# A change to a kernel

A Trainium2 kernel in raw Bass. Each change is traced through the code before it is run; then its result is given, and at the end why.

## The inputs

From the reference program:

~~~python
D_MODEL = 1024
BATCH = 1
SEQ = 512
DEPTH = 2
GRID_W = 64
CTX_LEN = 256
N_MIXERS = 4
HEAD_DIM = 64
ATTN_SCALE = HEAD_DIM ** -0.5
ROPE_THETA = 10000.0
NORM_EPS = 1e-6
Q_BLOCK = 128
N_MOD = 6
DA_HEADS = D_MODEL // (2 * HEAD_DIM)
NA_HEADS = D_MODEL // HEAD_DIM
NA_ROWS_MAX = 8
NA_COLS = 16
LRU_WIDTH = D_MODEL
LRU_BLOCK = 256
LRU_BLOCKS = LRU_WIDTH // LRU_BLOCK
LRU_CONV = 4
LRU_C = 8.0
GQA_Q_HEADS = D_MODEL // HEAD_DIM
GQA_KV_HEADS = GQA_Q_HEADS // 4
D_FF = 4 * D_MODEL
N_META = 16
BLOCK = 128
WINDOW = 128
RET_HEADS = 8
RET_QK_DIM = D_MODEL // 16
RET_V_DIM = D_MODEL // 8
ATT_Q_HEADS = 8
ATT_KV_HEADS = 2
ATT_GROUP = ATT_Q_HEADS // ATT_KV_HEADS
ATT_HEAD_DIM = D_MODEL // 16
ROPE_DIM = ATT_HEAD_DIM // 4
ROPE_THETA_2 = 500000.0
XPOS_THETA = 10000.0
D_FF_2 = 4 * D_MODEL
EPS = 1e-6
NEG_INF = -1e30
RET_QK = RET_HEADS * RET_QK_DIM
RET_V = RET_HEADS * RET_V_DIM
ATT_Q = ATT_Q_HEADS * ATT_HEAD_DIM
ATT_KV = ATT_KV_HEADS * ATT_HEAD_DIM
def setup_inputs(seed=0):
    out = dict(first_inputs(seed))
    for name, value in second_inputs(seed + 1).items():
        if name != "x":
            out[name + "_2"] = value
    return out
def setup_inputs(seed=0):
    import zlib
    import numpy as np
    out = dict(_drawn_inputs(seed))
    spreads = {}
    factors = {'norm1_g': 7.991,
     'a_q_norm_g': 8.0,
     'a_k_norm_g': 8.0,
     'a_lambda_q1': 4.96,
     'a_lambda_k1': 7.683,
     'a_lambda_q2': 4.882,
     'a_lambda_k2': 6.884,
     'a_subln_g': 3.7,
     'b_q_norm_g': 8.0,
     'b_k_norm_g': 8.0,
     'b_rpb': 23.563,
     'norm_mix_post_2': 7.536,
     'norm_ff_pre_2': 2.99,
     'norm_ff_post_2': 9.009,
     'attn_sink_2': 8.0}
    for name, (base, spread) in spreads.items():
        noise = np.random.default_rng([zlib.crc32(name.encode()), seed]).standard_normal(out[name].shape)
        drawn = base * np.exp(spread * noise) if base else spread * noise
        out[name] = jnp.asarray(drawn.astype(out[name].dtype))
    for name, factor in factors.items():
        out[name] = (out[name] * factor).astype(out[name].dtype)
    return out
~~~

## The kernel

This version passes the check below. Parts that the changes do not touch are left out, as marked.

~~~python
import itertools
from contextlib import ExitStack
import numpy as np
import concourse.bass as bass
from concourse import mybir
F32 = mybir.dt.float32
F32R = mybir.dt.float32r
ALU = mybir.AluOpType
ACT = mybir.ActivationFunctionType
AX = mybir.AxisListType.X
P = 128
D = 1024
KT = D // P
N_LAT, N_CTX, N_META = 512, 256, 16
N_ALL = N_LAT + N_CTX
N_HYB = N_META + N_LAT
HD = 64
SCALE = HD ** -0.5
EPS = 1e-6
GRID_W = 64
NEG = -1e30
# ... lines 22 to 26 left out
for _name, _n in (("c", 8), ("c_ctx", 8), ("norm1", 16), ("norm2", 16), ("b_mod", 96),
                  ("a_q", 1), ("a_k", 1), ("subln", 1), ("b_q", 1), ("b_k", 1),
                  ("mix_pre", 16), ("mix_post", 16), ("ff_pre", 16), ("ff_post", 16),
                  ("decay", 32), ("sink", 16)):
# ... lines 31 to 37 stand in the diff
        for s, (lo, hi) in enumerate(spans):
            odd = (hi - lo) % P
            for a, n in ([(lo, odd)] if odd else []) + [(a, P) for a in range(lo + odd, hi, P)]:
                self.tiles.append((s, a, n))
    def rows(self, span):
        return [(i, a, n) for i, (s, a, n) in enumerate(self.tiles) if s == span]
# ... lines 44 to 46 left out
    def then_inc(self, sem, value):
        return self
    def wait_ge(self, sem, value):
        return self
    def matmul(self, *a, **k):
        return self
    transpose = activation = tensor_tensor = tensor_scalar = scalar_tensor_tensor = matmul
    tensor_reduce = tensor_copy = reciprocal = memset = bn_stats = bn_aggr = dma_start = matmul
class Signals:
# ... lines 56 to 59 left out
    def tick(self, sem, *events, by=1):
        if sem not in self.sems:
            self.sems[sem] = self.new("s_" + sem)
        self.count[sem] = self.count.get(sem, 0) + by
        here = (self.sems[sem], self.count[sem])
        self.newest[sem.split("_")[0]] = here
        for event in events:
            self.place[event] = here
        return self.sems[sem], by
    def at(self, *event):
        return self.place.get(event, (None, 0))
# ... lines 71 to 76 left out
    def wait_ge(self, sem, value):
        if value > self.passed.get(id(sem), 0):
            self.passed[id(sem)] = value
            self.engine.wait_ge(sem, value)
# ... lines 81 to 93 left out
        self.reciprocal, self.memset = engine.reciprocal, engine.memset
# ... lines 95 to 106 left out
        self.pieces, self.due, self.share = [iter(p) for p in pieces], 0.0, total / calls
# ... lines 108 to 120 left out
def sweep(n, stages, fill):
    score, expo, turn_weights, values, scale_out, turn_out = stages
# ... lines 123 to 140 left out
def nothing(*i):
# ... lines 142 to 149 left out
def product_cost(tok, kt=KT):
    return sum(sum(cost_T(hi - lo, kt)) for lo, hi in tok.spans)
def program(nc, t):
    stack = ExitStack()
    with stack:
        base = nc.sbuf_base + (-nc.sbuf_base) % 64
        limit = nc.sbuf_top
        def sb(name, shape, dt, offset):
            size = int(np.prod(shape[1:])) * 4
            assert base + offset + size <= limit, (name, base + offset + size - limit)
            return nc.alloc_sbuf_tensor_at(name, shape, dt, offset=base + offset)
# ... lines 161 to 166 left out
        HB = KT * N_ALL * 4
# ... lines 168 to 170 left out
        o_lcl = o_scr + 6 * N_ALL * 4
# ... lines 172 to 175 left out
        X = sb("residual", [P, KT, N_META + N_ALL], F32, o_x)
        SCR = sb("scratch", [P, 6, N_ALL], F32, o_scr)
        con_at = [o_con]
        def con(name, cols):
            ap = sb(name, [P, cols], F32, con_at[0])
            con_at[0] += -(-cols * 4 // 32) * 32
            return ap
# ... lines 183 to 190 stand in the diff
        ROWS = con("mod_rows", 2 * P)[:, :]
        MOD = [con(f"mod{i}", 96) for i in range(2)]
        GS = con("gain_scale", 16)
        LOGD = con("log_decay", 32)
        LAMN = con("neg_lambda", 1)
# ... lines 196 to 200 left out
        HQ = con("query_scale", 2 * 48)
# ... lines 202 to 213 left out
        H_LO = sb("h_lo", [P, KT, N_ALL], F32R, o_h + HB)
        OT = sb("attn_out_T", [P, KT, N_ALL], F32, o_r)
        QK = [sb(f"qk{i}", [P, 4, N_ALL], F32, o_r + HB + i * 4 * N_ALL * 4) for i in range(2)]
        V = [sb(f"v{i}", [P, 6, 256], F32, o_r + HB + 8 * N_ALL * 4 + i * 6 * 256 * 4) for i in range(2)]
        HID = [sb(f"hidden_{n}", [P, KT, N_ALL], F32R, o_r + i * HB) for i, n in enumerate(("hi", "lo"))]
# ... lines 219 to 229 stand in the diff
        TAB = sb("hybrid_tables", [P, 4 * N_HYB + REL_W + 3 * P], F32, o_h + 2 * KT * HYB)
        OR = sb("retention_out_T", [P, KT, N_HYB], F32, o_r)
# ... lines 232 to 247 left out
        TMP = sb("hybrid_tmp", [P, 4, N_HYB], F32, o_lcl)
# ... lines 249 to 265 left out
        signals = Signals(lambda name: stack.enter_context(nc.semaphore(name)))
        tick, at, note = signals.tick, signals.at, signals.note
        OTHERS = ("pe", "act", "dve", "pool")
        ALL, LAT, HALVES = Tokens((0, N_LAT), (N_LAT, N_ALL)), Tokens((0, N_LAT)), Tokens((0, 256), (256, N_LAT))
        HYBRID, LATE = (Tokens((a, N_META + 256), (N_META + 256, N_HYB)) for a in (0, N_META))
        TURN = 3
# ... lines 272 to 278 stand in the diff
        def q_tokens(layer):
# ... lines 280 to 285 stand in the diff
            if qi == 4:
                return 0, N_META, [0], near_meta
# ... lines 288 to 319 left out
        def view_of(*job):
            return BANK[bank_of[job]]
        def tensor_program(e):
# ... lines 323 to 331 left out
            def take(*job):
                b = idle.pop(0)
                if holder[b] is not None:
                    e.wait_ge(*at("free", *holder[b]))
                holder[b] = job
                bank_of[job] = b
                return BANK[b]
            def close(*job):
                idle.append(bank_of[job])
# ... lines 341 to 498 left out
                def rows(k):
                    view = take("mod0", k)
                    e.wait_ge(*at("first", k))
                    e.wait_ge(*at("cs"))
                    for i in range(2):
                        for c in range(KT):
                            m = e.matmul(view[32 * (c % 4):32 * (c % 4) + 32, P * i:P * i + P], csp[:, c, :],
                                         FIRST[2 * k + i][:, c, :], start=(c < 4), stop=(c >= 4))
                    m.then_inc(*tick("pe_mod", ("modp0", k)))
                    return view
# ... lines 509 to 529 left out
            def project_heads(layer, g, w, ready):
# ... lines 531 to 550 left out
                before = None
                for hh in range(2):
                    for kind in range(2):
# ... lines 554 to 559 left out
                        before = (hh, kind)
# ... lines 561 to 583 left out
            def diff_units(g, fill):
                b = g % 2
                def score(i):
                    hh, qt = DIFF[i]
# ... lines 588 to 605 left out
                def expo(i):
                    for part in range(3 if DIFF[i][1] < 4 else 2):
                        close("s", 0, g, i, part)
                def turn_weights(i):
                    e.wait_ge(*at("w", 0, g, i))
                    for part, kts in enumerate((range(first_key(DIFF[i][1]) // P, 4), range(4, 6))):
                        if kts:
# ... lines 613 to 617 left out
                            m.then_inc(*tick("pe_turn", job))
                            close(*job)
                def values(i):
                    hh, qt = DIFF[i]
                    kts = range(first_key(qt) // P, 6)
                    view = take("o", 0, g, i)
                    e.wait_ge(*at("wt", 0, g, i))
                    e.wait_ge(*at("vd", 0, g, 2))
                    for k in kts:
                        m = e.matmul(view[:, 0:P], WT[:, P * k:P * k + P], V[b][:, k, P * hh:P * hh + P],
                                     start=(k == kts[0]), stop=(k == 5))
                    m.then_inc(*tick("pe_value", ("o", 0, g, i)))
                def turn_out(i):
                    close("o", 0, g, i)
                    view = take("ot", 0, g, i)
                    e.wait_ge(*at("out", 0, g, i))
                    e.transpose(view[:, 0:P], ON[i % 2], ident).then_inc(*tick("pe_value", ("ot", 0, g, i)))
                    close("ot", 0, g, i)
                sweep(len(DIFF), (score, expo, turn_weights, values, nothing, turn_out), fill)
                note("pe", "units", 0, g, "pe")
# ... lines 638 to 682 stand in the diff
                tok = q_tokens(layer)
                ready = normed(("n1", layer))
# ... lines 685 to 868 left out
                def turn_out(i):
                    pr, qi, sub = units[i]
                    _, nq, _, _ = geometry(qi)
                    if sub == 1:
                        view = take("ot", 2, layer, i)
                        e.wait_ge(*at("out", 2, layer, i))
                        e.transpose(view[:, 0:nq], AON[0:nq, qi, :], ident[0:nq, 0:nq]).then_inc(
                            *tick("pe_value", ("ot", 2, layer, i)))
                        close("ot", 2, layer, i)
# ... lines 878 to 914 left out
        def scalar_program(e):
# ... lines 916 to 994 left out
            def first_norm():
# ... lines 996 to 998 left out
                for k in range(KT):
                    if k > 2:
                        e.wait_ge(*at("sum", norm, k - 2))
                    to = SCR[:, 3 + k % 2, :] if k else SCR[:, 5, :]
# ... lines 1003 to 1022 left out
            def modulation(layer, m_from, m_to):
                for m0 in range(m_from, m_to, 2):
# ... lines 1025 to 1029 left out
                    e.activation(ROWS, view_of("mod", layer, m0)[:, 0:2 * P], ACT.Copy).then_inc(
                        *tick("act_mod", ("rows", layer, m0)))
                    yield 0.2
            def project_heads(layer, g, w):
# ... lines 1034 to 1036 left out
                before = False
                for hh in range(2):
                    for kind in range(2):
# ... lines 1040 to 1055 left out
                        before = True
                for part in range(3):
                    yield from product_N((w, 16 + 2 * g), 2)
                    job = ("v", layer, g, part)
# ... lines 1060 to 1067 stand in the diff
                for hh in range(2):
                    yield 2.0
            def diff_units(g, fill):
                b = g % 2
                def factor(i, j):
                    hh, qt = DIFF[i]
                    c = 48 * b + 8 * qt + 2 * hh + j
                    return HQ[:, c:c + 1]
                def expo(i):
                    e.wait_ge(*at("max", 0, g, i))
                    e.wait_ge(*(at("w", 0, g, i - 1) if i else at("w", 0, g - 1, 11)))
                    if DIFF[i][1] < 4:
                        for j in range(2):
                            job = ("s", 0, g, i, j)
                            e.activation(SCR[:, j, 0:N_LAT], view_of(*job), ACT.Exp, bias=small(i, 4 + j),
                                         scale=factor(i, j), accum_out=small(i, 6 + j)).then_inc(
                                *tick("act_attn", ("free", *job)))
                        job = ("s", 0, g, i, 2)
                        for j in range(2):
                            m = e.activation(SCR[:, j, N_LAT:N_ALL], view_of(*job)[:, 256 * j:256 * j + 256], ACT.Exp,
                                             bias=small(i, 4 + j), scale=factor(i, j), accum_out=small(i, 8 + j))
                        m.then_inc(*tick("act_attn", ("exp", 0, g, i), ("free", *job)))
                    else:
                        for j in range(2):
                            job = ("s", 0, g, i, j)
                            e.activation(SCR[:, j, N_LAT:N_ALL], view_of(*job)[:, 0:256], ACT.Exp, bias=small(i, 4 + j),
                                         scale=factor(i, j), accum_out=small(i, 6 + j)).then_inc(
                                *tick("act_attn", ("exp", 0, g, i), ("free", *job)))
                def turn_weights(i):
                    e.wait_ge(*(at("o", 0, g, i - 1) if i else at("o", 0, g - 1, 11)))
                    for part, (a, c) in enumerate(ALL.spans):
                        if a >= first_key(DIFF[i][1]):
                            job = ("t", 0, g, i, part)
                            e.wait_ge(*at(*job))
                            e.activation(WT[:, a:c], view_of(*job)[:, 0:c - a], ACT.Copy).then_inc(
                                *tick("act_attn", ("wt", 0, g, i), ("free", *job)))
                def values(i):
                    e.wait_ge(*at("o", 0, g, i))
                    e.wait_ge(*(at("rms", 0, g, i - 1) if i else at("rms", 0, g - 1, 11)))
                    e.activation(JUNK, view_of("o", 0, g, i)[:, 0:P], ACT.Square, accum_out=small(i, 14)).then_inc(
                        *tick("act_attn", ("rms", 0, g, i)))
                def turn_out(i):
                    hh, qt = DIFF[i]
                    k = 2 * g + hh
                    e.wait_ge(*at("ot", 0, g, i))
                    e.wait_ge(*at("subg"))
                    e.activation(OT[:, k, P * qt:P * qt + P], view_of("ot", 0, g, i)[:, 0:P], ACT.Copy,
                                 scale=SUBG[:, 0:1]).then_inc(
                        *tick("act_attn", ("free", "ot", 0, g, i), ("head", 0, k)))
                sweep(len(DIFF), (nothing, expo, turn_weights, values, nothing, turn_out), fill)
# ... lines 1118 to 1141 stand in the diff
                w, wo6, wo2 = (("a_w_qkv", "a_w_o6", "a_w_o2"), ("b_w_qkv", "b_w_o6", "b_w_o2"))[layer]
                tok = q_tokens(layer)
                run(project_heads(layer, 0, w))
                def head_split(k):
                    e.wait_ge(*at("projected", layer, 3, "pe"))
                    e.wait_ge(*at("head", layer, k))
                    e.activation(H_HI[:, k, 0:tok.n], OT[:, k, 0:tok.n], ACT.Copy).then_inc(
# ... lines 1149 to 1321 left out
                def expo(i):
                    _, nq, ts, _ = geometry(units[i][1])
                    n = 17 + P * len(ts)
                    e.wait_ge(*at("max", 2, layer, i))
                    if i >= 2:
                        e.wait_ge(*at("t", 2, layer, i - 2))
                    e.activation(P_[i % 2][0:nq, 0:n], S_[i % 2][0:nq, 0:n], ACT.Exp, bias=w_small(i, 0, nq),
                                 accum_out=w_small(i, 1, nq)).then_inc(*tick("act_attn", ("w", 2, layer, i)))
# ... lines 1330 to 1339 left out
                def turn_out(i):
                    pr, qi, sub = units[i]
                    q0, nq, _, _ = geometry(qi)
                    if sub == 1:
                        e.wait_ge(*at("ot", 2, layer, i))
                        e.activation(OA[:, pr, q0:q0 + nq], view_of("ot", 2, layer, i)[:, 0:nq], ACT.Copy).then_inc(
                            *tick("act_attn", ("free", "ot", 2, layer, i), ("oa", layer, pr)))
# ... lines 1347 to 1421 left out
        def vector_program(e):
# ... lines 1423 to 1629 left out
            def add_residual(layer, v, k, job, span, a, b, events, *earlier):
                e.wait_ge(*at("modd", layer, 47))
                e.wait_ge(*at(*earlier))
                e.wait_ge(*at("prod", *job, span))
                e.scalar_tensor_tensor(out=x_all(k, b)[:, a:b], in0=view_of(*job, span)[:, 0:b - a],
                                       scalar=mod(layer, v, k, stream(a)), in1=x_all(k, b)[:, a:b], op0=ALU.mult,
                                       op1=ALU.add).then_inc(*tick("dve_norm", *events, ("free", *job, span)))
            def project_heads(layer, g, w):
# ... lines 1638 to 1654 left out
                before = None
                for hh in range(2):
                    for kind in range(2):
# ... lines 1658 to 1661 left out
                        before = (hh, kind)
# ... lines 1663 to 1692 left out
            def diff_units(g, fill):
                b = g % 2
                def score(i):
                    hh, qt = DIFF[i]
# ... lines 1697 to 1712 left out
                    e.scalar_tensor_tensor(out=small(i, 4, 2), in0=small(i, 0, 2), scalar=-1.0, in1=HQ[:, c:c + 2],
                                           op0=ALU.mult, op1=ALU.mult).then_inc(*tick("dve_attn", ("max", 0, g, i)))
                def expo(i):
                    qt = DIFF[i][1]
# ... lines 1717 to 1719 left out
                    if qt < 4:
                        sums = small(i, 10, 2)
                        e.tensor_tensor(sums, small(i, 6, 2), small(i, 8, 2), ALU.add).then_inc(
                            *tick("dve_attn", ("sums", 0, g, i)))
                        e.wait_ge(*at("sums", 0, g, i))
                    e.reciprocal(small(i, 12), sums[:, 1:2]).then_inc(*tick("dve_attn", ("rc", 0, g, i)))
                    e.scalar_tensor_tensor(out=small(i, 13), in0=sums[:, 0:1], scalar=EPS, in1=sums[:, 0:1],
                                           op0=ALU.mult, op1=ALU.mult)
                    e.wait_ge(*at("rc", 0, g, i))
                    e.tensor_scalar(small(i, 15), small(i, 12), sums[:, 0:1], LAMN[:, 0:1], ALU.mult,
                                    ALU.mult).then_inc(*tick("dve_attn", ("ratio", 0, g, i)))
# ... lines 1731 to 1733 left out
                    e.scalar_tensor_tensor(out=SCR[:, 2 + i % 2, k0:N_ALL], in0=SCR[:, 1, k0:N_ALL], scalar=small(i, 15),
                                           in1=SCR[:, 0, k0:N_ALL], op0=ALU.mult, op1=ALU.add).then_inc(
                        *tick("dve_attn", ("w", 0, g, i)))
                def scale_out(i):
                    e.wait_ge(*at("inv", 0, g, i))
                    e.wait_ge(*(at("ot", 0, g, i - 2) if i > 1 else at("ot", 0, g - 1, 10 + i)))
                    e.tensor_scalar(ON[i % 2], view_of("o", 0, g, i)[:, 0:P], small(i, 17), None, ALU.mult).then_inc(
                        *tick("dve_attn", ("out", 0, g, i), ("free", "o", 0, g, i)))
                sweep(len(DIFF), (score, expo, nothing, nothing, scale_out, nothing), fill)
                note("dve", "units", 0, g, "dve")
# ... lines 1744 to 1779 stand in the diff
                tok = q_tokens(layer)
                n = tok.n
# ... lines 1782 to 1786 left out
                def output_part():
                    for k in range(6):
                        head_low(k)
# ... lines 1790 to 1796 stand in the diff
                for g in range(4):
                    if g < 3:
# ... lines 1799 to 1815 left out
            def mlp(name, hid, tok, w1, w2, finish, side=()):
                side = iter(side)
                a, n = tok.spans[0][0], tok.n
                for q in range(4):
                    for m in range(KT):
# ... lines 1821 to 1826 left out
                        e.tensor_tensor(SCR[:, 2 + j, a:n], SCR[:, j, a:n], SCR[:, j, a:n], ALU.mult).then_inc(
# ... lines 1828 to 1989 left out
                def values(i):
                    pr, qi, sub = units[i]
                    _, nq, ts, _ = geometry(qi)
                    e.wait_ge(*at("w", 2, layer, i))
                    e.reciprocal(w_small(i, 2, nq), w_small(i, 1, nq)).then_inc(*tick("dve_attn", ("rc", 2, layer, i)))
                    e.wait_ge(*at("rc", 2, layer, i))
                    e.wait_ge(*at("o", 2, layer, i))
                    if pr:
                        e.wait_ge(*at("ot", 2, layer, len(units) // 4 * (pr - 1) + 2 * qi + 1))
                    e.tensor_scalar(AON[0:nq, qi, HD * sub:HD * sub + HD], view_of("o", 2, layer, i)[0:nq, 0:HD],
                                    w_small(i, 2, nq), None, ALU.mult).then_inc(
                        *tick("dve_attn", ("out", 2, layer, i), ("free", "o", 2, layer, i)))
# ... lines 2002 to 2074 left out
        def pool_program(e):
# ... lines 2076 to 2087 left out
            def inverse_rms(norm, span):
                rows = norm_tokens(norm).rows(span)
# ... lines 2090 to 2101 left out
            def turn(post, norm, count):
                before = post or norm
# ... lines 2104 to 2134 left out
            def project_heads(layer, g):
# ... lines 2136 to 2146 left out
                before = None
                for hh in range(2):
                    for kind in range(2):
# ... lines 2150 to 2154 left out
                        before = (hh, kind)
# ... lines 2156 to 2169 left out
            def diff_units(g, fill):
                def values(i):
                    e.wait_ge(*at("rms", 0, g, i))
                    e.tensor_scalar(small(i, 16), small(i, 14), 1.0 / P, small(i, 13), ALU.mult, ALU.add).then_inc(
                        *tick("pool_attn", ("var", 0, g, i)))
                    e.wait_ge(*at("var", 0, g, i))
                    e.tensor_tensor(small(i, 17), small(i, 16), EXPO[:, 0:1], ALU.pow).then_inc(
                        *tick("pool_attn", ("inv", 0, g, i)))
# ... lines 2178 to 2207 stand in the diff
                def output_part():
                    for k in range(6):
# ... lines 2210 to 2215 left out
                for g in range(4):
# ... lines 2217 to 2219 left out
                    else:
                        run(side)
# ... lines 2222 to 2227 stand in the diff
            def hybrid_layer(layer):
                tok, units = kept(layer), WINDOW[layer]
# ... lines 2230 to 2285 left out
                def score(i):
                    pr, qi, sub = units[i]
# ... lines 2288 to 2397 left out
    return np.ascontiguousarray(np.concatenate(parts, axis=1))
def shape_constants():
# ... lines 2400 to 2406 left out
    axial = swap(i ^ 1)
    xpos = swap(np.where(d < 32, i + 32, i - 32))
    rope = swap(np.where(d < 8, i + 8, np.where(d < 16, i - 8, i)))
# ... lines 2410 to 2416 stand in the diff
    near_meta = np.where(128 + i[None, :] - meta_q <= P, 0.0, NEG).astype(f)
# ... lines 2418 to 2426 stand in the diff
    con_axial = np.concatenate([np.cos(ang), np.sin(ang) * np.where(d % 2 == 0, -1, 1)[:, None]], axis=1).astype(f)
    pos = np.arange(N_HYB, dtype=f)
    fr = (f(10000.0) ** (-np.arange(0, 64, 2, dtype=f) / f(64))).astype(f)
# ... lines 2430 to 2434 left out
    rc = np.where(turned, np.cos(ang), 1.0)
    rs = np.where(turned, np.sin(ang) * np.where(d < 8, -1, 1)[:, None], 0.0)
    rel = np.arange(REL_W)[None, :] - N_LAT - i[:, None]
# ... lines 2438 to 2453 stand in the diff
    for n in "ab":
        wo = a[f"{n}_w_o"][0]
        out[f"{n}_w_o6"] = tiles_of(wo[:6 * P])
        out[f"{n}_w_o2"] = np.ascontiguousarray(
# ... lines 2458 to 2485 left out
~~~

## The check

Each version is built for the chip and then run in the instruction-level simulator with its race detector on. The run must end, and the outputs must be finite and agree with the reference within bounds. A version can fail by a data race, a semaphore race, a deadlock, NaN or inf, wrong values, a read of memory that it has not written, or a refusal by the build. The simulator fills memory that was never written with NaN and refuses most reads of bytes that still belong to an earlier tile. The race detector takes semaphore waits and drains, with what follows from them, as order. Queue order serves between TensorE's matmuls and transposes, except in the row-tile case below; on another engine it does not order a compute instruction's write after an earlier compute instruction's read, whatever the distance. It also counts as data races, when nothing orders them, two engines on one PSUM bank and 32-partition quadrant, reads included; two matmuls from different row tiles of one tiling mode into one bank and quadrant; and two Pool instructions in which different Q7 cores both read or both write the same 16 partitions, the cores being counted from each operand's start partition. A wait on an engine's compute instruction covers its earlier compute instructions. Most reads of SBUF or PSUM bytes last written under another tensor's name are refused, padding included.

## Change 1, to the kernel above

~~~diff
--- before.py
+++ after.py
@@ -31,7 +31,6 @@
     VEC_COLS[_name] = _at
     _at += _n
 N_VEC = _at
-RPB_W = 31 * 13 + GRID_W
 class Tokens:
     def __init__(self, *spans):
         self.spans, self.n, self.tiles = spans, spans[-1][1], []
@@ -183,8 +182,8 @@
         SHARED = con("shape_constants", t["con_shared"].shape[1])
         VEC = con("vectors", N_VEC)
         ident, perm_axial = SHARED[:, 0:128], SHARED[:, 128:256]
-        col_in, col_out = SHARED[:, 256:320], SHARED[:, 320:384]
-        ones, pair_ones, quarters = SHARED[:, 384:385], SHARED[:, 385:387], SHARED[:, 387:389]
+        outside = [SHARED[:, 256 + 32 * i:288 + 32 * i] for i in range(3)]
+        ones, pair_ones, quarters = SHARED[:, 352:353], SHARED[:, 353:355], SHARED[:, 355:357]
         near = con("modulation_or_window_mask", 3 * P)[:, :]
         CS = near[:, 0:8 * 32]
         csp = CS.rearrange("p (k s) -> p k s", s=32)
@@ -219,11 +218,15 @@
         LCL = sb("axial_table", [P, 1024], F32, o_lcl)
         AXC, AXS = LCL[:, 0:512], LCL[:, 512:1024]
         SCR2 = sb("rotate_scratch", [P, 1024], F32, o_lcl + 4096)
-        BAND = [sb(f"band{i}", [P, 14, 64], F32, o_lcl + i * 14 * 64 * 4) for i in range(2)]
-        BIAS = con("bias_rows", RPB_W)
+        BAND = [sb(f"band{i}", [P, 32, 8], F32, o_lcl + i * 256 * 4) for i in range(8)]
+        ROW = con("attn_rows", 3 * P)
         WT = con("weights_T", N_ALL)
-        ON = [BIAS[:, P * i:P * i + P] for i in range(2)]
-        JUNK = BIAS[:, 2 * P:3 * P]
+        ON = [ROW[:, P * i:P * i + P] for i in range(2)]
+        JUNK = ROW[:, 2 * P:3 * P]
+        ATTN = SCR[:, 0:4, :].rearrange("p a b -> p (a b)")
+        NS = [[ATTN[:, 512 * (2 * i + s):512 * (2 * i + s) + 512] for s in range(2)] for i in range(2)]
+        NWT = [ATTN[:, 2048 + 512 * s:2560 + 512 * s] for s in range(2)]
+        V_EDGE = [QK[i][:, 0:2, N_LAT:N_ALL] for i in range(2)]
         SQH = SCR[:, 4:6, :]
         U_HI = sb("u_hi", [P, KT, N_HYB], F32R, o_h)
         U_LO = sb("u_lo", [P, KT, N_HYB], F32R, o_h + KT * HYB)
@@ -272,7 +275,8 @@
         STAT_AT, ROWS_AT = {3: 0, 8: 3}, {3: 1, 8: 6}
         ROW_TILES = [(N_META + P * i, P) for i in range(4)] + [(0, N_META)]
         DIFF = [(hh, qt) for hh in range(2) for qt in range(6)]
-        NEAR = [(tt, qt, sub) for tt in range(2) for sub in range(2) for qt in range(4)]
+        NEAR = [(tt, qt) for tt in range(2) for qt in range(4)]
+        BANDS = [(g, tt, kind, sub) for g in range(4) for tt in range(2) for kind in range(3) for sub in range(2)]
         WINDOW = [[(pr, qi, sub) for pr in range(4) for qi in range(5 - layer) for sub in range(2)]
                   for layer in range(2)]
         MIX_COST = 12 * 0.7 + 6 * 0.2
@@ -280,6 +284,17 @@
             return ALL if layer == 0 else LAT
         def first_key(qt):
             return 0 if qt < 4 else N_LAT
+        def near_kind(qt):
+            return (0, 1, 1, 2)[qt]
+        def near_keys(qt):
+            ctx = (N_LAT, N_ALL)
+            if near_kind(qt) != 1:
+                return [(0, (0, 256)), (256, ctx)] if qt == 0 else [(0, (256, N_ALL))]
+            return [(0, (P * qt + P, P * qt + P + HD)), (HD, (P * qt - HD, P * qt + P)), (256, ctx)]
+        def near_values(b, qt):
+            local = [V[b][:, qt // 2 * 2 + i, :] for i in range(2)] if near_kind(qt) != 1 else \
+                [V_EDGE[b][:, qt - 1, :], V[b][:, qt, :]]
+            return local + [V[b][:, 4, :], V[b][:, 5, :]]
         def small(i, j, n=1):
             return SMALL[:, 32 * (i % 2) + j:32 * (i % 2) + j + n]
         def geometry(qi):
@@ -638,45 +653,41 @@
             def near_units(g, fill):
                 b = g % 2
                 def score(i):
-                    tt, qt, sub = NEAR[i]
-                    r = slice(HD * sub, HD * sub + HD)
+                    tt, qt = NEAR[i]
                     e.wait_ge(*at("kd", 1, g, 1))
-                    for part, (a, c) in enumerate(ALL.spans):
-                        job = ("s", 1, g, i, part)
-                        view = take(*job)
-                        e.matmul(view[:, 0:c - a], QK[b][r, tt, P * qt:P * qt + P], QK[b][r, 2 + tt, a:c],
-                                 start=True, stop=True).then_inc(*tick(("pe_scoreu", "pe_scorel")[sub], job))
-                        close(*job)
+                    views = [take("s", 1, g, i, s) for s in range(2)]
+                    pieces = near_keys(qt)
+                    for to, (a, c) in pieces:
+                        for s in range(2):
+                            r = slice(HD * s, HD * s + HD)
+                            m = e.matmul(views[s][:, to:to + c - a], QK[b][r, tt, P * qt:P * qt + P],
+                                         QK[b][r, 2 + tt, a:c], start=True, stop=True)
+                            if (a, c) == pieces[-1][1]:
+                                m.then_inc(*tick(("pe_scoreu", "pe_scorel")[s], ("s", 1, g, i, s)))
+                    for s in range(2):
+                        close("s", 1, g, i, s)
                 def turn_weights(i):
-                    e.wait_ge(*at("w", 1, g, i))
-                    for part, kts in enumerate((range(4), range(4, 6))):
-                        job = ("t", 1, g, i, part)
-                        view = take(*job)
-                        for k in kts:
-                            m = e.transpose(view[:, P * (k - kts[0]):P * (k - kts[0]) + P],
-                                            SCR[:, 2 + i % 2, P * k:P * k + P], ident)
-                        m.then_inc(*tick("pe_turn", job))
-                        close(*job)
+                    for s in range(2):
+                        view = take("t", 1, g, i, s)
+                        e.wait_ge(*at("n", 1, g, i, s))
+                        for k in range(4):
+                            m = e.transpose(view[:, P * k:P * k + P], NS[i % 2][s][:, P * k:P * k + P], ident)
+                        m.then_inc(*tick("pe_turn", ("t", 1, g, i, s)))
+                        close("t", 1, g, i, s)
                 def values(i):
-                    tt, qt, sub = NEAR[i]
-                    v0 = P * tt + HD * sub
+                    tt, qt = NEAR[i]
                     view = take("o", 1, g, i)
-                    e.wait_ge(*at("wt", 1, g, i))
+                    e.wait_ge(*at("wt", 1, g, i, 0))
+                    e.wait_ge(*at("wt", 1, g, i, 1))
                     e.wait_ge(*at("vd", 1, g, 2))
-                    for k in range(6):
-                        m = e.matmul(view[:, 0:HD], WT[:, P * k:P * k + P], V[b][:, k, v0:v0 + HD],
-                                     start=(k == 0), stop=(k == 5))
+                    for k, v in enumerate(near_values(b, qt)):
+                        for s in range(2):
+                            v0 = P * tt + HD * s
+                            m = e.matmul(view[HD * s:HD * s + HD, 0:P], v[:, v0:v0 + HD], NWT[s][:, P * k:P * k + P],
+                                         start=(k == 0), stop=(k == 3))
                     m.then_inc(*tick("pe_value", ("o", 1, g, i)))
                     close("o", 1, g, i)
-                def turn_out(i):
-                    tt, qt, sub = NEAR[i]
-                    if sub == 1:
-                        view = take("ot", 1, g, i)
-                        e.wait_ge(*at("out", 1, g, i))
-                        e.transpose(view[:, 0:P], OT[:, qt, N_LAT:N_LAT + P], ident).then_inc(
-                            *tick("pe_value", ("ot", 1, g, i)))
-                        close("ot", 1, g, i)
-                sweep(len(NEAR), (score, nothing, turn_weights, values, nothing, turn_out), fill)
+                sweep(len(NEAR), (score, nothing, turn_weights, values, nothing, nothing), fill)
                 note("pe", "units", 1, g, "pe")
             def attention_layer(layer, side):
                 w, wo6, wo2 = (("a_w_qkv", "a_w_o6", "a_w_o2"), ("b_w_qkv", "b_w_o6", "b_w_o2"))[layer]
@@ -1060,8 +1071,11 @@
                     e.wait_ge(*at("prod", *job))
                     for other in OTHERS:
                         e.wait_ge(*at("units", layer, g - 2, other))
-                    e.activation(V[b][:, 2 * part:2 * part + 2, :],
-                                 view_of(*job).rearrange("p (j c) -> p j c", c=2 * P), ACT.Copy).then_inc(
+                    tiles = view_of(*job).rearrange("p (j c) -> p j c", c=2 * P)
+                    if layer == 1 and part < 2:
+                        r = (slice(HD, P), slice(0, HD))[part]
+                        e.activation(V_EDGE[b][r], tiles[r], ACT.Copy)
+                    e.activation(V[b][:, 2 * part:2 * part + 2, :], tiles, ACT.Copy).then_inc(
                         *tick("act_proj", ("vd", layer, g, part), ("free", *job)))
                     if part == 0:
                         yield 1.5
@@ -1118,24 +1132,25 @@
                 note("act", "units", 0, g, "act")
             def near_units(g, fill):
                 def expo(i):
-                    e.wait_ge(*at("max", 1, g, i))
-                    e.wait_ge(*(at("t", 1, g, i - 2, 1) if i > 1 else at("t", 1, g - 1, 14 + i, 1)))
-                    e.activation(SCR[:, 2 + i % 2, :], SCR[:, i % 2, :], ACT.Exp, bias=small(i, 0),
-                                 accum_out=small(i, 1)).then_inc(*tick("act_attn", ("w", 1, g, i)))
+                    for s in range(2):
+                        x = NS[i % 2][s]
+                        e.wait_ge(*at("max", 1, g, i, s))
+                        e.activation(x, x, ACT.Exp, bias=small(i, s), accum_out=small(i, 2 + s)).then_inc(
+                            *tick("act_attn", ("w", 1, g, i, s)))
                 def turn_weights(i):
-                    e.wait_ge(*(at("o", 1, g, i - 1) if i else at("o", 1, g - 1, 15)))
-                    for part, (a, c) in enumerate(ALL.spans):
-                        job = ("t", 1, g, i, part)
+                    e.wait_ge(*(at("o", 1, g, i - 1) if i else at("o", 1, g - 1, 7)))
+                    for s in range(2):
+                        job = ("t", 1, g, i, s)
                         e.wait_ge(*at(*job))
-                        e.activation(WT[:, a:c], view_of(*job)[:, 0:c - a], ACT.Copy).then_inc(
-                            *tick("act_attn", ("wt", 1, g, i), ("free", *job)))
+                        e.activation(NWT[s], view_of(*job), ACT.Copy).then_inc(
+                            *tick("act_attn", ("wt", 1, g, i, s), ("free", *job)))
                 def turn_out(i):
-                    tt, qt, sub = NEAR[i]
-                    if sub == 1:
-                        k = 2 * g + tt
-                        e.wait_ge(*at("ot", 1, g, i))
-                        e.activation(OT[:, k, P * qt:P * qt + P], view_of("ot", 1, g, i)[:, 0:P], ACT.Copy).then_inc(
-                            *tick("act_attn", ("free", "ot", 1, g, i), ("head", 1, k)))
+                    tt, qt = NEAR[i]
+                    k = 2 * g + tt
+                    e.wait_ge(*at("o", 1, g, i))
+                    e.activation(OT[:, k, 0:N_LAT].rearrange("p (r c) -> p c r", c=GRID_W)[:, 16 * qt:16 * qt + 16, :],
+                                 view_of("o", 1, g, i)[:, 0:P].rearrange("p (c r) -> p c r", r=8), ACT.Copy).then_inc(
+                        *tick("act_attn", ("free", "o", 1, g, i), ("head", 1, k)))
                 sweep(len(NEAR), (nothing, expo, turn_weights, nothing, nothing, turn_out), fill)
                 note("act", "units", 1, g, "act")
             def attention_layer(layer, side):
@@ -1744,36 +1759,34 @@
             def near_units(g, fill):
                 b = g % 2
                 def score(i):
-                    tt, qt, sub = NEAR[i]
-                    h = 4 * g + 2 * tt + sub
-                    bd = BAND[h % 2][:, 6 - 2 * qt:14 - 2 * qt, :].rearrange("p j c -> p (j c)")
-                    c = 48 * b + 8 * qt + 2 * tt + sub
-                    sc, s_ = HQ[:, c:c + 1], SCR[:, i % 2, :]
+                    tt, qt = NEAR[i]
                     e.wait_ge(*at("hq", 1, g))
-                    e.wait_ge(*at("band", h))
-                    e.wait_ge(*(at("w", 1, g, i - 2) if i > 1 else at("w", 1, g - 1, 14 + i)))
-                    e.wait_ge(*(at("out", 1, g, i - 2) if i > 1 else at("out", 1, g - 1, 14 + i)))
-                    e.wait_ge(*at("s", 1, g, i, 0))
-                    e.scalar_tensor_tensor(out=s_[:, 0:N_LAT], in0=view_of("s", 1, g, i, 0), scalar=sc, in1=bd,
-                                           op0=ALU.mult, op1=ALU.add).then_inc(
-                        *tick("dve_attn", ("free", "s", 1, g, i, 0)))
-                    e.wait_ge(*at("s", 1, g, i, 1))
-                    e.tensor_scalar(s_[:, N_LAT:N_ALL], view_of("s", 1, g, i, 1)[:, 0:256], sc, None,
-                                    ALU.mult).then_inc(*tick("dve_attn", ("sc", 1, g, i), ("free", "s", 1, g, i, 1)))
-                    e.wait_ge(*at("sc", 1, g, i))
-                    e.tensor_reduce(small(i, 0), s_[:, :], AX, ALU.max, negate=True).then_inc(
-                        *tick("dve_attn", ("max", 1, g, i)))
-                def values(i):
-                    tt, qt, sub = NEAR[i]
-                    e.wait_ge(*at("w", 1, g, i))
-                    e.reciprocal(small(i, 2), small(i, 1)).then_inc(*tick("dve_attn", ("rc", 1, g, i)))
+                    for s in range(2):
+                        c = 48 * b + 8 * qt + 2 * tt + s
+                        sc, x, view = HQ[:, c:c + 1], NS[i % 2][s], view_of("s", 1, g, i, s)
+                        n = BANDS.index((g, tt, near_kind(qt), s))
+                        e.wait_ge(*at("band", n))
+                        e.wait_ge(*(at("t", 1, g, i - 2, s) if i > 1 else at("t", 1, g - 1, 6 + i, s)))
+                        e.wait_ge(*at("s", 1, g, i, s))
+                        e.scalar_tensor_tensor(out=x[:, 0:256], in0=view[:, 0:256], scalar=sc,
+                                               in1=BAND[n % 8][:, :, :].rearrange("p j r -> p (j r)"), op0=ALU.mult,
+                                               op1=ALU.add)
+                        e.tensor_scalar(x[:, 256:512], view[:, 256:512], sc, None, ALU.mult).then_inc(
+                            *tick("dve_attn", ("sc", 1, g, i, s), ("free", "s", 1, g, i, s)))
+                    for s in range(2):
+                        e.wait_ge(*at("sc", 1, g, i, s))
+                        e.tensor_reduce(small(i, s), NS[i % 2][s], AX, ALU.max, negate=True).then_inc(
+                            *tick("dve_attn", ("max", 1, g, i, s)))
+                def expo(i):
+                    for s in range(2):
+                        e.wait_ge(*at("w", 1, g, i, s))
+                    e.reciprocal(small(i, 4, 2), small(i, 2, 2)).then_inc(*tick("dve_attn", ("rc", 1, g, i)))
                     e.wait_ge(*at("rc", 1, g, i))
-                    e.wait_ge(*at("o", 1, g, i))
-                    e.wait_ge(*(at("ot", 1, g, 4 + qt) if tt else at("ot", 1, g - 1, 12 + qt)))
-                    e.tensor_scalar(OT[:, qt, N_LAT + HD * sub:N_LAT + HD * sub + HD], view_of("o", 1, g, i)[:, 0:HD],
-                                    small(i, 2), None, ALU.mult).then_inc(
-                        *tick("dve_attn", ("out", 1, g, i), ("free", "o", 1, g, i)))
-                sweep(len(NEAR), (score, nothing, nothing, values, nothing, nothing), fill)
+                    for s in range(2):
+                        x = NS[i % 2][s]
+                        e.tensor_scalar(x, x, small(i, 4 + s), None, ALU.mult).then_inc(
+                            *tick("dve_attn", ("n", 1, g, i, s)))
+                sweep(len(NEAR), (score, expo, nothing, nothing, nothing, nothing), fill)
                 note("dve", "units", 1, g, "dve")
             def attention_layer(layer, side):
                 w, wo6, wo2 = (("a_w_qkv", "a_w_o6", "a_w_o2"), ("b_w_qkv", "b_w_o6", "b_w_o2"))[layer]
@@ -1790,7 +1803,8 @@
                         yield 0.3
                     for m in range(KT):
                         def evacuate(span, lo, hi):
-                            add_residual(layer, 2, m, ("wo6", layer, m), span, lo, hi, [("xo6", layer, m)], "none")
+                            add_residual(layer, 2, m, ("wo6", layer, m), span, lo, hi, [("xo6", layer, m)],
+                                         *(("grid", m) if layer else ("none",)))
                         yield from product_T((wo6, m), tok, evacuate, 6)
                 side = iter(side)
                 units, calls = ((diff_units, 3 * len(DIFF)), (near_units, 3 * len(NEAR)))[layer]
@@ -2178,30 +2192,39 @@
                 sweep(len(DIFF), (nothing, nothing, nothing, values, nothing, nothing), fill)
                 note("pool", "units", 0, g, "pool")
             def near_units(g, fill):
-                made = set()
-                def band(h):
-                    made.add(h)
-                    bd = BAND[h % 2]
-                    e.wait_ge(*at("b1", h - 1))
-                    e.dma_start(BIAS[:, :], t["rpb"][h]).then_inc(*tick("dma_rpb", ("rpb", h), by=16))
-                    shifted = bass.AP(BIAS, 0, [[RPB_W, P], [31, 14], [1, GRID_W]])
-                    ci = col_in.unsqueeze(1).to_broadcast([P, 14, 64])
-                    co = col_out.unsqueeze(1).to_broadcast([P, 14, 64])
-                    e.wait_ge(*at("rpb", h))
-                    e.wait_ge(*(at("sc", 1, g, 4 * (h % 4 - 2) + 3) if h % 4 > 1 else
-                                at("sc", 1, g - 1, 4 * (h % 4 + 2) + 3)))
-                    e.tensor_tensor(bd[:, :, :], shifted, ci, ALU.mult).then_inc(*tick("pool_attn", ("b1", h)))
-                    e.wait_ge(*at("b1", h))
-                    e.tensor_tensor(bd[:, :, :], bd[:, :, :], co, ALU.add).then_inc(*tick("pool_attn", ("band", h)))
+                def bands(n):
+                    for s in range(2):
+                        before = BANDS[n + s - 8] if n + s >= 8 else None
+                        if before:
+                            e.wait_ge(*at("sc", 1, before[0], 4 * before[1] + (0, 2, 3)[before[2]], before[3]))
+                        h, kind = 4 * g + 2 * BANDS[n][1] + s, BANDS[n][2]
+                        if BANDS[n][0] > g:
+                            h += 4
+                        e.dma_start(BAND[(n + s) % 8][:, :, :].rearrange("p j r -> p (j r)"),
+                                    t["rpb"][3 * h + kind]).then_inc(*tick(f"dma_rpb{s}", ("rpb", n + s), by=16))
+                    for s in range(2):
+                        x = BAND[(n + s) % 8][:, :, :]
+                        e.wait_ge(*at("rpb", n + s))
+                        e.tensor_tensor(x, x, outside[kind].unsqueeze(2).to_broadcast([P, 32, 8]), ALU.add).then_inc(
+                            *tick("pool_attn", ("band", n + s)))
                 def score(i):
-                    tt, qt, sub = NEAR[i]
-                    h = 4 * g + 2 * tt + sub
-                    if qt == 0 and h not in made:
-                        band(h)
-                    if qt == 1 and h + 1 < 4 * g + 4:
-                        band(h + 1)
+                    tt, qt = NEAR[i]
+                    n = BANDS.index((g, tt, near_kind(qt), 0))
+                    if (g, i) == (0, 0):
+                        bands(n)
+                    if qt != 2 and n + 2 < len(BANDS):
+                        bands(n + 2)
                 sweep(len(NEAR), (score, nothing, nothing, nothing, nothing, nothing), fill)
                 note("pool", "units", 1, g, "pool")
+            def to_rows():
+                for k in range(KT):
+                    x, tmp = X[:, k, N_META:N_META + N_LAT], WT[:, 0:N_LAT]
+                    for span in range(2):
+                        e.wait_ge(*at("nt", ("n1", 1), k, span))
+                    e.tensor_copy(tmp.rearrange("p (r c) -> p c r", c=GRID_W),
+                                  x.rearrange("p (c r) -> p c r", r=8)).then_inc(*tick("pool_norm", ("gridx", k)))
+                    e.wait_ge(*at("gridx", k))
+                    e.tensor_copy(x, tmp).then_inc(*tick("pool_norm", ("grid", k)))
             def attention_layer(layer, side):
                 tok = q_tokens(layer)
                 run(project_heads(layer, 0))
@@ -2222,6 +2245,8 @@
                         fill = Fill(calls, 1.8 + KT * product_cost(tok, 6), output_part())
                     units(g, fill)
                     fill.rest()
+                    if (layer, g) == (1, 0):
+                        to_rows()
                 fence("wo", layer)
                 turn(None, ("n2", layer), KT)
                 fence("mlp", layer)
@@ -2410,7 +2435,8 @@
     col = np.arange(GRID_W)
     start = np.clip(col - 8, 0, GRID_W - 16)
     inside = (col[None, :] >= start[:, None]) & (col[None, :] < start[:, None] + 16)
-    inside = np.tile(inside, (2, 1)).astype(f)
+    outside = np.where(inside[near_columns()[0][:, i // 8][:, :, None], near_columns()[1][:, None, :]], 0.0, NEG)
+    outside = outside.transpose(1, 0, 2).reshape(P, 3 * 32)
     j = np.arange(3 * P)[None, :]
     near = np.where(np.abs(j - P - i[:, None]) <= P, 0.0, NEG).astype(f)
     meta_q = 112 + np.arange(P)[:, None]
@@ -2418,9 +2444,9 @@
     ones = np.ones((P, 1), f)
     pair_ones = (i[:, None] // HD == np.arange(2)[None, :]).astype(f)
     quarters = (i[:, None] % 32 == np.arange(2)[None, :]).astype(f)
-    shared = np.concatenate([np.eye(P, dtype=f), axial, inside, (1 - inside) * f(NEG),
+    shared = np.concatenate([np.eye(P, dtype=f), axial, outside,
                              ones, pair_ones, quarters], axis=1).astype(f)
-    tok = np.arange(N_LAT)
+    tok = by_columns(np.arange(N_LAT))
     inv = (f(10000.0) ** (-np.arange(16, dtype=f) / f(16))).astype(f)
     ang = np.concatenate([(tok // GRID_W).astype(f)[:, None] * inv, (tok % GRID_W).astype(f)[:, None] * inv], axis=1)
     ang = ang[:, d // 2].T.astype(f)
@@ -2438,16 +2464,22 @@
     con_hybrid = np.concatenate([xc, xs, rc, rs, rel, xpos, rope, near_meta], axis=1).astype(f)
     return {"con_shared": shared, "con_near": near, "con_axial": np.ascontiguousarray(con_axial),
             "con_hybrid": np.ascontiguousarray(con_hybrid)}
+def by_columns(x):
+    return np.ascontiguousarray(x.reshape(8, GRID_W, -1).swapaxes(0, 1).reshape(x.shape))
+def near_columns():
+    q = np.stack([np.arange(16) + 16 * i for i in (0, 1, 3)])
+    return q, np.stack([np.arange(32), np.r_[32:40, 8:32], 32 + np.arange(32)])
 def layout(a):
     out = shape_constants()
     out["vec"] = host_vectors(a)
     lam = np.stack([a[n].reshape(-1) for n in ("a_lambda_q1", "a_lambda_k1", "a_lambda_q2", "a_lambda_k2")])
     out["lambdas"] = np.ascontiguousarray(np.broadcast_to(lam.reshape(1, -1), (P, 4 * HD)))
     rows = lambda x: np.ascontiguousarray(x.reshape(-1, KT, P).transpose(2, 1, 0))
-    out["x"], out["ctx"], out["meta"] = rows(a["x"][0]), rows(a["ctx"][0]), rows(a["meta_tokens_2"])
-    flat = np.concatenate([np.zeros(P, np.float32), a["b_rpb"].reshape(-1), np.zeros(P, np.float32)])
-    start = P + 15 * 31 * np.arange(16)[:, None] + (31 + 15 - 31 * (np.arange(P) // 64) - np.arange(P) % 64)[None, :]
-    out["rpb"] = np.stack([np.stack([flat[i:i + RPB_W] for i in row]) for row in start])
+    out["x"], out["ctx"], out["meta"] = rows(by_columns(a["x"][0])), rows(a["ctx"][0]), rows(a["meta_tokens_2"])
+    qc, kc = near_columns()
+    c, r = np.clip(kc[:, None, :] - qc[:, :, None], -15, 15) + 15, np.arange(8)[None, :] - np.arange(8)[:, None] + 7
+    out["rpb"] = np.ascontiguousarray(
+        a["b_rpb"][0][:, r[None, None, :, None, :], c[:, :, None, :, None]].reshape(48, P, 256))
     for n in "ab":
         w = a[f"{n}_w_qkv"][0]
         out[f"{n}_w_qkv"] = np.concatenate([tiles_of(w[:, :2 * D]), wide_tiles(w[:, 2 * D:])])
~~~

### Trace

1. The hunks in diff order.
 - `RPB_W` goes.
 - `SHARED` holds three 32-column `outside` masks.
 - `BAND` becomes 8 x [P,32,8] at `o_lcl`; `BIAS` becomes `ROW`; `NS`, `NWT` (on `SCR`) and `V_EDGE` (on `QK`) appear.
 - `NEAR` has 8 units; `BANDS` and the key/value helpers are new.
 - PE `near_units`: two score banks, two transpose banks, one `o` bank.
 - ACT: `V_EDGE` copies, in-place exp, `NWT`, `OT` scatter.
 - DVE: scores, maxima, normalisation; `add_residual` waits `("grid", m)` in layer 1.
 - Pool: `bands` with `dma_rpb0/1`; `to_rows` on `X` and `WT`.
 - Host: masks, column order, `rpb` of [48,P,256].

2. Geometry. `near_keys(1)` gives score columns 0:64 keys 256:320 (grid columns 32..39), 64:256 keys 64:256 (columns 8..31), then context. `near_columns` kind 1 is `np.r_[32:40, 8:32]`, the same order. Unit qt=0 takes columns 0..31. Unit qt=3 takes 256:768 in one 512-column matmul, columns 32..63. Queries 16..31 have windows 8..38, which fit; queries 48..63 need 40..63, which fit. The masks index partition `i // 8` as column, and the rpb reshape puts (column, row) in P and (32, 8) in 256. They agree.

3. Does `V_EDGE` match those keys? For qt=1 chunk 0 needs partitions 0:64 from V tile 2 and 64:128 from tile 0. Part 0 writes `slice(HD, P)` from tiles 0 and 1; part 1 writes `slice(0, HD)` from tiles 2 and 3. Slots 0 and 1 therefore hold (2,0) and (3,1), as qt=1 and qt=2 need. PE waits `("vd", 1, g, 2)`, an ACT increment after both. Rewriting follows `("units", layer, g - 2, "pe")`. These are query context columns, and layer 1 queries are `LAT`; the earlier `hidden_lo` bytes were read by PE matmuls that the `prod` wait covers. Closed.

4. Space and aliasing. `ATTN` is 4*768 = 3072 columns: `NS` uses 0:2048, `NWT` 2048:3072. `BAND` uses 8*1024 = 8192 bytes, inside the 8448 bytes `TMP` has at the same offset. The constant area shrinks, since 448 bias columns become 384.

5. Can `NS` be overwritten early? Score(i) waits `at("t", 1, g, i - 2, s)`; that transpose follows `n(i-2,s)`, which follows `w(i-2,s)`. At i=0 the wait names unit 6 of group g-1, at i=1 unit 7; both exist among 0..7. ACT exp waits `max`, whose reduce waited `sc`; the `sc` increment covers the preceding `scalar_tensor_tensor`. The `small` columns 0..5 go through the same chain, and `rc` is waited before its pointer read. Closed.

6. Values matmul. Outputs sit at PSUM partitions 0:64 and 64:128 of one bank, so the two groups hold different quadrants; the Trainium skill's PSUM page says groups in different quadrants are independent, so both `start=(k == 0)` are safe. M=64, K=128 are legal. The final increment is on the last matmul, s=1. ACT `turn_out` waits `o`, reads, and frees the bank; `NWT` rewriting waits `o(i-1)`. `("head", 1, k)` ends at qt=3 for each k.

7. Bank rotation and stalls. The lines of `sweep` are left out. The former DVE score waited `out(i-2)` from its own `values(i-2)`, so stage `values(i-2)` must precede `score(i)`, and hence `turn_weights(i-2)` does as well. The new `t(i-2)` wait is therefore reachable. No cycle shows in the printed lines.

8. Bands. Is one DMA semaphore shared by two transfers in flight? `bands` issues n on `dma_rpb0` and n+1 on `dma_rpb1`, then waits both before returning, so each has at most one outstanding. First trip: n=0, then n+2=2. Reuse at n=8 (g=1, tt=0, kind 1, sub 0) waits `sc` for BANDS[0] = (0,0,0,0), unit 0. BANDS[2] has kind 1 and maps to unit 2, its last user. The mask add is in place after `rpb`; DVE waits `band`. Closed.

9. `to_rows`. Per k the lines are: wait `nt` for spans 0 and 1; `e.tensor_copy(tmp..., x...)` with `("gridx", k)`; `e.wait_ge(*at("gridx", k))`; `e.tensor_copy(x, tmp)` with `("grid", k)`. The transposition is right: x is (c r), tmp is (r c), each viewed as p c r. The true read-after-write inside one k is closed by the `gridx` wait.

10. Across trips, is `tmp` safe? It is the same `WT[:, 0:N_LAT]`, 2048 bytes per partition, for every k. Call `gridx` value v after k=0 and `grid` value v+1. Trip k=0 waits v, then issues the copy reading `WT` whose completion makes v+1. Trip k=1 waits only `("nt", ("n1", 1), 1, 0)` and the same for span 1, then writes `WT`. Those are normalisation events for feature tile 1; the normalisation takes `X`, and its tile 1 does not wait on `grid` of tile 0. Trip 1's wait on `gridx` (v+2) comes after its own write. So nothing makes the write at k=1 follow the read at k=0. A middle trip, k=4 after k=3, and the last, k=7 after k=6, are the same: seven such pairs.

11. Could Pool queue order serve? The detector does not order a compute instruction's write after an earlier compute instruction's read by queue order on an engine other than TensorE. The Trainium skill's GPSIMD page also says that completion does not hold back the next Pool instruction. The kernel itself adds such waits elsewhere: ACT waits `("rms", 0, g, i - 1)` before its own rewrite of `JUNK`. The only reader of `("grid", m)` is DVE in `add_residual`, later and on another engine. The suspicion stands.

12. Weighing. The masks, edges, `NS` chain and band ring hold in the printed lines; bank rotation and who emits `nt` rest on unprinted lines. The unordered overwrite of `WT` in `to_rows` happens on every schedule, right after layer 1's first group, before any output could be compared. The forecast is a data race between Pool's copy out of `WT` for k and its copy into `WT` for k+1.

Verdict before the run: it fails with a data race (chance of passing: 5 in 100).

### Result

The version failed with a data race.

~~~text
RaceCondition: Single-core race (core 0)
WRITE(weights_T_100) without proper synchronization with prior op READ(weights_T_100) which is Pool instruction #210, but this WRITE is only synchronized with Pool instructions through #209.
Prior Instruction I-40767 :  PL TensorCopy wait:S[s_pool_norm]>=36 out=[dt.float32@residual_58_set+16:[[6272, 128], [1, 512]]] in=[dt.float32@weights_T_100_set:[[768, 128], [1, 512]]]  update:S[s_pool_norm]++1
Current Instruction I-40768 :  PL TensorCopy out=[dt.float32@weights_T_100_set:[[768, 128], [1, 64], [64, 8]]] in=[dt.float32@residual_58_set+800:[[6272, 128], [1, 512]]]  update:S[s_pool_norm]++1
~~~

## Trying a fix

Step 10 already found this fault. Pool instruction #210, I-40767, is `e.tensor_copy(x, tmp)` reading `WT`; I-40768 is the next trip's copy into `tmp`, ordered only through #209, the `gridx` copy. A repair has to make each trip wait for the previous trip's `grid`.

~~~diff
--- before.py
+++ after.py
@@ -2222,4 +2222,5 @@
                     for span in range(2):
                         e.wait_ge(*at("nt", ("n1", 1), k, span))
+                    e.wait_ge(*at("grid", k - 1))
                     e.tensor_copy(tmp.rearrange("p (r c) -> p c r", c=GRID_W),
                                   x.rearrange("p (c r) -> p c r", r=8)).then_inc(*tick("pool_norm", ("gridx", k)))
~~~

The wait on `("grid", k - 1)` orders the previous read of `WT` before each new write; at k=0 the name is absent, so `at` gives 0 and no wait is emitted. The event is ticked by Pool itself one line earlier, so no deadlock arises, and no space is added. What remains is a fault the race hid: earlier readers of `WT` from layer 0, or bank rotation and the left-out lines in layer 1. Chance of passing: 66 in 100.

The patched version passed the check.

The run confirms the cause, and that the race hid no second fault that the check finds; it was not run on a chip. The one added line ran alone and cures the fault. It gives up any overlap of a trip's first copy with the previous trip's second. The forecast's "one line earlier" is wrong: `("grid", k - 1)` is ticked in the previous trip's last line, before the `nt` waits. "A repair has to" is too strong as well: a drain, or a temporary buffer of its own for each trip, would also remove the unordered overwrite.

## Why change 1 failed

The rule that decides the case comes from the check's text: outside TensorE, queue order does not order a compute instruction's write after an earlier compute instruction's read, so the second such write to a reused buffer needs a semaphore wait or a drain, or what follows from them, that puts it after the last read. Before the change `to_rows` did not exist, so Pool had no such loop over `WT`.

On a chip, harm is unlikely: both copies start at partition 0 over 128 partitions, so each Q7 core overwrites only what it read itself. The GPSIMD page says a core starts the next instruction once its share is finished, and warns about different cores. Not run on a chip.

The trace in hindsight. The trace's forecast was right, and step 10 decided it. Step 4 is false at "448 bias columns become 384": `RPB_W` was 31 * 13 + 64 = 467, so the area still shrinks. Step 8 is false at "n=8 (g=1, tt=0, kind 1, sub 0)": each g has 12 entries, so `BANDS[8]` is (0, 1, 1, 0); its wait on unit 0 was right. Step 11's example is of another kind: the `rms` wait puts a write of `JUNK` after an earlier write, not after a read. Step 7 rests on the left-out `sweep`, and step 10 on unprinted lines that emit `nt`. The race stopped the first run, so that run left step 7's doubt about stalls open; the patched version leaves every `sweep` call as it was and ran to its end, which settles it.

To carry over. When compute instructions in a loop on any engine other than TensorE reuse one temporary buffer, check that a semaphore wait or a drain, or what follows from them, puts the next trip's write after the previous trip's last read, not only after the previous write; under this checker queue order does not supply that.
